# A change to a kernel

A Trainium2 kernel in raw Bass. Each change is traced through the code before it is run; then its result is given, and at the end why.

## The inputs

From the reference program:

~~~python
D_MODEL = 1024
BATCH = 1
SEQ = 512
DEPTH = 2
GRID_W = 64
CTX_LEN = 256
HEAD_DIM = 64
A_HEADS = 8
A_KV_HEADS = 2
C_HEADS = 8
C_KV_HEADS = 2
WINDOW = 128
BLOCK = 128
BRANCH_WIDTH = A_HEADS * HEAD_DIM
B_WIDTH = BRANCH_WIDTH
CONV_W = 3
N_BRANCH = 3
N_MOD = 6
ROPE_THETA = 10000.0
PEER_HEADS = 8
N_KEYS = 128
N_EXPERTS = N_KEYS * N_KEYS
PEER_TOPK = 16
PEER_QDIM = 256
PEER_BLOCK = 128
IN_COLS = (A_HEADS + 2 * A_KV_HEADS + C_HEADS + 2 * C_KV_HEADS) * HEAD_DIM + 3 * B_WIDTH + N_BRANCH * D_MODEL
DEEPNORM_ALPHA = (2 * DEPTH) ** 0.25
DEEPNORM_BETA = (8 * DEPTH) ** -0.25
LN_EPS = 1e-6
RMS_EPS = 1e-6
NEG_INF = -1e30
ATTN_SCALE = HEAD_DIM ** -0.5
kernel_name = 'hybrid_dit_gqa_conv_swa_peer'
_drawn_inputs = setup_inputs
def setup_inputs(seed: int = 0) -> dict:
    key = jax.random.key(seed)
    ks = jax.random.split(key, 21)
    L = DEPTH
    D = D_MODEL
    def nrm(k, shape, scale):
        return jax.random.normal(k, shape, jnp.float32) * scale
    return {
        'x': nrm(ks[0], (BATCH, SEQ, D), 1.0),
        'c': nrm(ks[1], (BATCH, D), 1.0),
        'ctx': nrm(ks[2], (BATCH, CTX_LEN, D), 1.0),
        'c_ctx': nrm(ks[3], (D,), 1.0),
        'w_mod': nrm(ks[4], (L, D, N_MOD * D), 0.5 * D ** -0.5),
        'b_mod': nrm(ks[5], (L, N_MOD * D), 0.02),
        'w_in': nrm(ks[6], (L, D, IN_COLS), D ** -0.5),
        'q_norm': 1.0 + nrm(ks[7], (L, HEAD_DIM), 0.02),
        'k_norm': 1.0 + nrm(ks[8], (L, HEAD_DIM), 0.02),
        'conv_w': nrm(ks[9], (L, CONV_W, B_WIDTH), CONV_W ** -0.5),
        'sink': nrm(ks[10], (L, C_HEADS), 0.5),
        'w_branch': nrm(ks[11], (L, N_BRANCH, BRANCH_WIDTH, D), DEEPNORM_BETA * BRANCH_WIDTH ** -0.5),
        'w_out': nrm(ks[12], (L, D, D), DEEPNORM_BETA * D ** -0.5),
        'ln1_g': 1.0 + nrm(ks[13], (L, D), 0.02),
        'ln1_b': nrm(ks[14], (L, D), 0.02),
        'w_pq': nrm(ks[15], (L, D, PEER_HEADS * PEER_QDIM), D ** -0.5),
        'sub_keys': nrm(ks[16], (L, PEER_HEADS, 2, N_KEYS, PEER_QDIM // 2), (PEER_QDIM // 2) ** -0.5),
        'u_tab': nrm(ks[17], (L, N_EXPERTS, D), D ** -0.5),
        'v_tab': nrm(ks[18], (L, N_EXPERTS, D), DEEPNORM_BETA * PEER_HEADS ** -0.5),
        'ln2_g': 1.0 + nrm(ks[19], (L, D), 0.02),
        'ln2_b': nrm(ks[20], (L, D), 0.02),
    }
def setup_inputs(seed=0):
    import zlib
    import numpy as np
    out = dict(_drawn_inputs(seed))
    spreads = {}
    factors = {'ctx': 8.0, 'c_ctx': 7.128, 'b_mod': 7.952, 'q_norm': 8.0, 'k_norm': 8.0, 'sink': 64.0}
    for name, (base, spread) in spreads.items():
        noise = np.random.default_rng([zlib.crc32(name.encode()), seed]).standard_normal(out[name].shape)
        drawn = base * np.exp(spread * noise) if base else spread * noise
        out[name] = __import__('jax').numpy.asarray(drawn.astype(out[name].dtype))
    for name, factor in factors.items():
        out[name] = (out[name] * factor).astype(out[name].dtype)
    return out
~~~

## The kernel

This version passes the check below. Parts that the changes do not touch are left out, as marked.

~~~python
from contextlib import ExitStack
import concourse.bass as bass
from concourse import mybir
P = 128
D = 1024
KD = D // P
LAYERS = 2
LAT, CTX = 4, 2
TILES = LAT + CTX
TOK = TILES * P
HD = 64
HEADS = 8
KV = 2
BW = HEADS * HD
BC = BW // P
SCALE = HD ** -0.5
ALPHA = (2 * LAYERS) ** 0.25
EPS = 1e-6
NEG = -1e30
LOWEST = -3.4e38
PH = 8
TOPK = 16
NK = 128
EXPERTS = NK * NK
# ... lines 25 to 32 stand in the diff
COUNT = (TILES, LAT)
KEYS = [(0, (4, 5)), (0, (0, 1)), (0, (2, 3)), (1, (4, 5)), (1, (0, 1)), (1, (2,)), (1, (3,))]
LATE = 6
QUERIES = [(0, 4, False), (0, 0, False), (0, 2, True), (1, 0, False), (1, 2, True)]
CONVS = [(0, 4, 0, 256, 0), (0, 0, 0, 258, 0), (0, 2, 254, 258, 2), (1, 0, 0, 258, 0), (1, 2, 254, 258, 2)]
BRANCHES = (1, 2, 0)
GROUP_CHUNKS = ((0, 1, 2, 3, 4, 5), (0, 1, 2, 3, 4, 5), (0, 1, 2, 3)) * 2 + ((4, 5), (4, 5))
OPENING = (0, 3, 2, 5, 1, 4)
SPLIT = 6
SH1, SC1, G1, SH2, SC2, G2 = range(6)
MODS = 12
BY_PRODUCT = (0, 1, 2, 3) + tuple(range(MODS + 4, 2 * MODS))
BLOCKS = [(0, b) for b in range(16, 48)] + [(1, b) for b in range(16)]
GROUPS_BY_DOT = len(BLOCKS) // 4
ASKED_TOGETHER = ((4, 5), (8, 9))
ENDED_TOGETHER = ((4, 5), (8, 9))
TEAMS = ((0,), (1,), (2, 3), (4, 5), (6, 7), (8, 9))
F32 = mybir.dt.float32
U32 = mybir.dt.uint32
ALU = mybir.AluOpType
ACT = mybir.ActivationFunctionType
AX = mybir.AxisListType.X
T_G1, T_L1G, T_L1B, T_G2, T_L2G, T_L2B, NROWS = 0, 2, 3, 4, 6, 7, 8
E_G2, E_L2G, E_L2B = range(3)
ROWS = ((E_G2, T_G2 + 1, 0), (E_L2G, T_L2G, 0), (E_L2B, T_L2B, 0), (E_G2, T_G2, 0),
        (E_G2, T_G2, 1), (E_L2G, T_L2G, 1), (E_L2B, T_L2B, 1))
def rows_for_end(n):
    return 3 if n < 2 else 4 if n < 6 else 7
def asks(n):
    return all(n != second for _, second in ASKED_TOGETHER)
# ... lines 63 to 71 left out
def keys_job(j):
    tiles = KEYS[j][1]
    return ([[("xt", j, i)] for i in range(len(tiles))] + [[("kvp", j, part)] for part in range(4)] + [[("kvv", j)]]
            + [[("kvr", j, i)] for i in range(len(tiles))] + [[("kvt", j)]])
def queries_job(j):
    return ([[("qx", j)]] + [[("qp", j, 0, part)] for part in range(4)] + [[("qs", j), ("qp", j, 1, 0)]]
            + [[("qr", j, 0, 0), ("qp", j, 1, 1)], [("qr", j, 0, 1), ("qp", j, 1, 2)], [("qp", j, 1, 3)], [("qt", j, 0)]]
            + [[("qr", j, 1, 0)], [("qr", j, 1, 1)], [("qt", j, 1)]])
def conv_job(j):
    return [[("cv", j, st)] for st in range(16)]
def attention(pairs):
    out = [[] for _ in range(4 * len(pairs) + 3)]
    for i, (m, q) in enumerate(pairs):
        out[4 * i].append(("sc", m, q))
        for off, kind in ((0, "va"), (2, "yc")):
            if i:
                out[4 * i + off].append((kind,) + pairs[i - 1])
        for off, kind in ((1, "mx"), (2, "ex"), (3, "rs"), (3, "tp"), (3, "ev")):
            out[4 * i + off].append((kind, m, q))
    out[-3].append(("va",) + pairs[-1])
    out[-1].append(("yc",) + pairs[-1])
    return out
def near_part(*tiles, team=None):
    return [loads_of(*tiles, team=team)] + attention([(m, q) for m in tiles for q in range(4)])
def loads_of(*tiles, team=None):
    return [("iw", m) for m in tiles] + ([("in", team)] if team is not None else [])
# ... lines 98 to 101 left out
def merge_first(g):
    out = []
    tiles = TEAMS[g]
    for e in range(6):
        for part in GROUP_CHUNKS[e]:
            out.append([("gp", g, e, part)])
            if e % 3 and part == 1:
                out[-1] += [("ml", m, e - 1) for m in tiles]
            if part == 4:
                out[-1] += [("sg", m, e) for m in tiles]
        if e % 3 == 2:
            out[-1] += [("sg", m, e) for m in tiles]
    if g:
        out[-1].append(("iq", g))
    return out
# ... lines 117 to 128 left out
def merge_last(m):
    out = [[("ga", m, 0, 0)], [("ga", m, 0, 1)], [("ga", m, 1, 0), ("mk", m, 0)], [("ga", m, 1, 1)],
           [("mt", m, 0), ("mk", m, 1)], [("wo", m, 0)], [("wo", m, 1)], [("mt", m, 1), ("wo", m, 2)]]
    out += [[("wo", m, 3)], [("wo", m, 4)], [("rw", m, 0), ("wo", m, 5)], [("wo", m, 6)], [("rc", m), ("wo", m, 7)]]
    return out + [[("on", m, 0)], [("rw", m, 1), ("on", m, 1)]] + [[("on", m, st)] for st in range(2, 7)]
def merge_last_of_two(a, b):
    out = [[("ga", a, 0, 0)], [("ga", a, 0, 1)], [("ga", a, 1, 0), ("mk", a, 0), ("mk", b, 0)], [("ga", a, 1, 1)],
# ... lines 136 to 139 left out
def opening():
    out = [[("xp", 0, 0)], [("xp", 0, 1)]] + modulations(range(4)) + [[("xt", 0, 0)], [("xt", 0, 1)]]
    cv = iter(conv_job(0))
    keys, asked = keys_job(0), queries_job(0)
# ... lines 144 to 149 left out
    out += [conv(), [("qt", 0, 0)], conv(("qr", 0, 1, 0)), conv(("qr", 0, 1, 1)), [("qt", 0, 1)]] + list(cv)
    beside = merge_opening()
    beside[0] = [("iw", 0), ("iq", 0)] + beside[0]
    beside[4] = [("in", 0)] + beside[4]
    near = attention([(0, q) for q in range(8)])
    for i in range(max(len(near), len(beside))):
        if i < len(beside):
            out.append(beside[i])
        if i < len(near):
            out.append(near[i])
    out += merge_last(0)
    long = [g for g in out if any(d[0] in ("kvp", "cv", "qp", "gp", "wo") for d in g)]
    for i in range(len(BLOCKS)):
        long[1 + i * (len(long) - 9) // len(BLOCKS)].append(("md", i))
    last = next(i for i, g in enumerate(out) if ("md", 31) in g)
    out[last].append(("tab", 0))
    return out
def modulations(which):
    which = list(which)
    return ([[("mod", b, 0)] + ([("mod", which[i - 1], 1)] if i else []) for i, b in enumerate(which)]
            + [[("mod", which[-1], 1)]])
def plan():
    out = []
    def alone(groups):
        for g in groups:
            out.append((None, list(g)))
    def spread_over(at, groups, lo, hi):
        for i, g in enumerate(groups):
            at.setdefault(lo + i * (hi - lo) // len(groups), []).extend(g)
# ... lines 179 to 185 stand in the diff
        return far + (merge_last(*tiles) if len(tiles) == 1 else merge_last_of_two(*tiles))
    alone(opening())
    lead(0)
    def hosted(n):
        at = {}
        def put(groups, lo, hi):
# ... lines 192 to 216 stand in the diff
            put(near_part(6)[1:], 90, 126)
        elif n == 5:
            put([[("tab", 1)]], 20, 21)
            put(keys_job(5) + conv_job(3), 42, 66)
            put([loads_of(7, team=4)], 66, 67)
            put(near_part(7)[1:] + merge_first(4), 70, 128)
# ... lines 223 to 236 stand in the diff
    for l in range(LAYERS):
        for S in range(P * COUNT[l] + BEHIND + 8):
            n = FIRST[l] + S // P
            at = hosted(n) if S % P == 0 and S // P < COUNT[l] else at if S % P else {}
            out.append(((l, S), at.get(S % P, [])))
        if l == 0:
            alone(keys_job(LATE) + attention_alone(SPLIT) + merge_last(SPLIT))
            lead(SPLIT)
    return out
ENDS = {"kvt": "kv", "on": "out", "turn": "turn", "hn": "hn", "row": "row", "tab": "tab", "sg": "sg", "ml": "ml", "mt": "mt",
        "ev": "ev", "yc": "yc", "mod": "mod", "qt": "q", "cv": "cv"}
LAST = {"on": 6, "mod": 1, "qt": 1, "cv": 15}
def stages_before(steps):
    count = dict.fromkeys(ENDS.values(), 0)
    out = {}
    for _, beside in steps:
        for d in beside:
            out[d] = dict(count)
            if d[0] in ENDS and (d[0] not in LAST or d[2] == LAST[d[0]]):
                count[ENDS[d[0]]] += 1
    return out
def number_among(steps):
    count, out = {}, {}
    for _, beside in steps:
        for d in beside:
            count[d[0]] = out[d] = count.get(d[0], 0) + 1
    return out
def chunk_counts(steps):
    used, n, product = {}, 0, 0
    for at, beside in steps:
        if at:
# ... lines 268 to 270 left out
            if k in (8, 9) and i + LEAD < PH * COUNT[l] and asks((j + LEAD) // PH):
                n += 1
                used["q", j + LEAD, k - 8] = n
        for d in beside:
# ... lines 275 to 278 left out
            elif d[0] in ("kvp", "qp", "gp", "ga", "wo") or d[0] == "cv" and d[2] % 4 < 3:
# ... lines 280 to 287 left out
def slots():
# ... lines 289 to 293 left out
        earlier = users.setdefault(slot, [])
# ... lines 295 to 298 left out
    for l in range(LAYERS):
        r0, n = P * FIRST[l], P * COUNT[l]
        for S in range(n + BEHIND):
            if S < n:
                u_at[r0 + S] = take("u", UR, ("dots_done", r0 + S + 1))
            if S >= BEHIND:
                row = r0 + S - BEHIND
                ring = "u" if S >= n and (S - n) % (UR + VR) >= VR else "v"
                v_at[row] = take(ring, UR if ring == "u" else VR, ("v_used", row + 1))
# ... lines 308 to 319 left out
    def wait_ge(self, name, n):
        if n > self.seen.get(name, 0):
            self.eng.wait_ge(self.sems[name], n)
            self.seen[name] = n
def hybrid_dit_peer(nc, x, ctx, cc, c_rows, w_mod, w_modt, b_mod, w_qkv, q_norm, k_norm, conv_w, sink, w_conv, w_gb,
                    w_out, ln, w_pq, sub_keys, u_tab, v_tab, rope_c, rope_s, out):
    with ExitStack() as stack:
# ... lines 327 to 337 left out
        hn = sb("hn", [P, D])
# ... lines 339 to 392 left out
        idxf = sb("idxf", [P, 2, PAIR])
# ... lines 394 to 462 left out
        def far_bank(m, hf):
            return 5 + 2 * hf if len(ended_with(m)) == 1 else 4 + 2 * hf + place_ended(m)
        def turned_bank(m, hf):
            return 4 + hf if len(ended_with(m)) == 1 else 4 + 2 * hf + place_ended(m)
# ... lines 467 to 473 left out
        ps = stack.enter_context(nc.psum_tensor("ps", [P, 8 * BW], F32))
        def bank(b, lo=0, hi=BW):
# ... lines 476 to 485 left out
        s = {n: sem(n) for n in (
# ... lines 487 to 490 left out
            "m_evac m_done mt_mm mT_done y_read var_m std_m x_mid ht_mm hT_done hn_done keys_in "
            "qT_copied sc_mm sc_copied top_done exp_done idx_done gate_done it_mm it_done dots_done gelu_done "
            "coef_done ct_mm spread_done v_used f_read var_e std_e x_new x_out v_chain a_chain").split()}
# ... lines 494 to 502 left out
        PLAN = plan()
# ... lines 504 to 509 left out
        BEFORE = stages_before(PLAN)
        READ = {m: n + 1 for n, m in enumerate(d[1] for _, beside in PLAN for d in beside if d[0] == "on" and d[2] == 0)}
# ... lines 512 to 531 left out
        def mod_number(b):
            return BY_PRODUCT.index(b)
# ... lines 534 to 558 left out
        def _(sp):
# ... lines 560 to 569 left out
            def turned_left(d):
                w.wait_ge("w_used", USED["product", d])
                for k in range(BEFORE[d]["kv"]):
                    if kept(k):
                        w.wait_ge(f"xsp{k}", 16 * len(KEYS[k][1]))
            def step(d):
# ... lines 576 to 586 left out
                elif kind == "qx" and QUERIES[d[1]][2]:
                    l = QUERIES[d[1]][0]
                    w.wait_ge("x_mid", BEFORE[d]["out"])
# ... lines 590 to 599 left out
                elif kind == "iw":
                    m = d[1]
                    l, t = ORDER[m]
                    c = BEFORE[d]
# ... lines 604 to 609 left out
                elif kind == "in":
                    c = BEFORE[d]
# ... lines 612 to 632 left out
                elif kind == "ga":
# ... lines 634 to 636 left out
                elif kind == "lead":
                    l, jj, st = d[1:]
                    if st == 0:
                        if jj == 0:
# ... lines 641 to 643 left out
                        for part in range(2):
                            wpq_chunk(PH * FIRST[l] + jj, part)
# ... lines 646 to 648 left out
            for at, (peer, steps) in enumerate(PLAN):
                if peer:
                    l, S = peer
                    i, k = divmod(S, TOPK)
                    j, end = PH * FIRST[l] + i, PH * (FIRST[l] + COUNT[l])
                    if j + LEAD < end and k in (8, 9) and asks((j + LEAD) // PH):
                        wpq_chunk(j + LEAD, k - 8)
# ... lines 656 to 674 left out
        def _(pool):
# ... lines 676 to 702 left out
            def gather_u(row):
                j, k = divmod(row, TOPK)
                w.wait_ge("idx_done", j + 1)
                before = U_AT[row][3]
# ... lines 707 to 709 left out
                u, landed, _ = held(U_AT[row])
# ... lines 711 to 713 left out
            def gather_v(row):
                pair, at = divmod(row, PAIR)
                w.wait_ge("it_done", pair + 1)
                before = V_AT[row][3]
# ... lines 718 to 720 left out
                v, landed, _ = held(V_AT[row])
# ... lines 722 to 732 left out
        def _(pe):
            w = Waits(pe, s)
            ring = [0]
            far_count = [0]
            pe.wait_ge(s["ident_made"], 2)
            def chunk():
                c = ring[0]
                ring[0] += 1
                pe.wait_ge(w_in[c % NS], 16 * (c // NS + 1))
                return wring[:, c % NS, :]
            def mm(o, lhsT, rhs, first=True, last=True):
                return nc.tensor.matmul(o, lhsT, rhs, start=first, stop=last, skip_group_check=True)
            def turn(o, src):
                return nc.tensor.transpose(o, src, ident[:])
            def free_banks(d):
                c = BEFORE[d]
                w.wait_ge("kT_done", c["kv"])
                w.wait_ge("qTc_done", c["q"])
                w.wait_ge("yb_done", 4 * c["cv"])
                w.wait_ge("x_mid", c["out"])
                w.wait_ge("hT_done", c["turn"])
                w.wait_ge("hn_done", c["hn"])
                w.wait_ge("mod_done", c["mod"])
                w.wait_ge("row_done", c["row"])
                w.wait_ge("pts_done", c["ev"])
                w.wait_ge("yT_done", c["yc"])
                w.wait_ge("sg_done", c["sg"])
                w.wait_ge("m_evac", c["ml"])
                w.wait_ge("mT_done", c["mt"])
            def mod(b, st):
                l, e = divmod(b, MODS)
# ... lines 764 to 770 stand in the diff
                    for part in range(4):
                        src = chunk().rearrange("p (a b) -> p a b", b=BW)
                        for a in range(2):
                            k = 2 * part + a
                            for c in range(4):
                                m = mm(bank(base + e % 2)[32 * c:32 * c + 32, 0:P], csilu[:, k, :],
                                       src[:, a, c * P:(c + 1) * P], k == 0, k == KD - 1)
                        m.then_inc(s["w_used"], 1)
                else:
                    w.wait_ge("mod_copied", n + 1)
                    w.wait_ge("mod_done", n - 1)
                    turn(bank(base + 2 + e % 2, 0, P), msb[:, e % 2, :]).then_inc(s["mod_tr"], 1)
            def to_all(b, l, r):
                w.wait_ge("cols_done", l + 1)
                for k in range(KD):
                    m = mm(bank(b + k // 4, k % 4 * P, (k % 4 + 1) * P), cols[:, l, k, r:r + 1].to_broadcast([P, P]), ident[:])
                return m
            def row(r):
                _, at, l = ROWS[r]
                free_banks(("row", r))
                to_all(4 + 2 * (r % 2), l, at).then_inc(s["row_mm"], 1)
            def mixer_rows(m, part):
                l, t = ORDER[m]
                if part == 0:
                    w.wait_ge("mT_done", DONE["mt", ended_with(m)[-1], 1])
                    k = to_all(4, l, T_G1 + int(t >= LAT))
                else:
                    w.wait_ge("y_read", max(READ[k] for k in ended_with(m)))
                    to_all(6, l, T_L1G)
                    k = to_all(4, l, T_L1B)
                k.then_inc(s["rb_mm"], 1)
            def turned(j, i):
# ... lines 803 to 813 left out
                for k in range(KD):
                    m = turn(bank(b + k // 4, k % 4 * P, (k % 4 + 1) * P), x_all[:, tiles[i], k * P:(k + 1) * P])
# ... lines 816 to 824 left out
            def turn_keys(j):
                w.wait_ge("rk_done", XT_BEFORE[j + 1])
                w.wait_ge("v_copied", j + 1)
                for i in range(len(KEYS[j][1])):
                    for br in range(2):
                        src = rkl[:, br * P:(br + 1) * P] if j == LATE else rk[:, i, br * P:(br + 1) * P]
                        m = turn(bank(4, (2 * br + i) * P, (2 * br + i + 1) * P), src)
# ... lines 832 to 845 left out
            def turn_queries(j, br):
                w.wait_ge("rqc_done" if br else "rqa_done", 2 * j + 2)
                for i in range(2):
                    for k in range(BC):
                        m = turn(bank(4 + 2 * br + i, k * P, (k + 1) * P), rq[:, i, k * P:(k + 1) * P])
# ... lines 851 to 869 left out
            def scores(m, q):
# ... lines 871 to 881 left out
                if at:
                    w.wait_ge("f_read", FIRST[1])
                    w.wait_ge("spread_done", PH * FIRST[1] // 2)
                    w.wait_ge("sc_copied", PH * FIRST[1])
# ... lines 886 to 903 left out
            def turn_p(m, q):
# ... lines 905 to 909 left out
                for half in range(2):
                    w.wait_ge("p_done", 3 * a + half + 1)
                    for b in range(len(near)):
                        k = turn(bank(b0 + 2 * half, b * P, (b + 1) * P), p_[:, half, b * P:(b + 1) * P])
                k.then_inc(s["pt_mm"], 1)
                w.wait_ge("p_done", 3 * a + 3)
                for half in range(2):
                    for b in range(len(far)):
                        o = (len(near) + b) * P
                        k = turn(bank(b0 + 1, (2 * half + b) * P, (2 * half + b + 1) * P), p_[:, half, o:o + P])
# ... lines 920 to 938 left out
                k.then_inc(s["pv_mm"], 1)
            def merge(g, e, part):
                tiles = TEAMS[g]
                branch = BRANCHES[e % 3]
                if (e, part) == (0, 0) and g:
                    free_banks(("gp", g, e, part))
                    w.wait_ge("t_in", 16 * tiles[-1])
                elif (e, part) == (0, 0):
                    w.wait_ge("yb_done", 4)
                elif (e, part) == (3, 0) and g:
                    free_banks(("gp", g, e, part))
                elif (e, part) == (OPENING[4], 4) and not g:
                    w.wait_ge("yT_done", DONE["yc", 0, 3])
                elif (e, part) == (0, 4):
                    w.wait_ge("y_in", 16 * (tiles[-1] + 1))
                src = chunk().rearrange("p (a b) -> p a b", b=BW)
                for i, m in enumerate(tiles):
                    b = merge_bank(m, e)
                    if part == 0:
                        if gates_before(m, e) is not None:
                            w.wait_ge("sg_done", DONE["sg", m, gates_before(m, e)])
                    elif part == 4 and group_before(m, e) is not None:
                        w.wait_ge("m_evac", DONE["ml", m, group_before(m, e)])
                    for a in range(2):
                        if part < 4:
                            k = 2 * part + a
                            x_ = mm(bank(b), xTt[i][:, k, :] if m else xTg[:, k, 0:P], src[:, a, :], k == 0, k == KD - 1)
                        else:
                            k = 2 * (part - 4) + a
                            x_ = mm(bank(b + 1), (conv_of(m) if branch == 1 else ynear[i])[:, k, :], src[:, a, :], k == 0, k == BC - 1)
                x_.then_inc(s["w_used"], 1)
            def merge_far(m, hf, part):
                if part == 0:
                    w.wait_ge("pts_done", DONE["ev", ended_with(m)[-1], 7])
                    w.wait_ge("yT_done", DONE["yc", ended_with(m)[-1], 7])
                src = chunk().rearrange("p (a b) -> p a b", b=BW)
                for each in ended_with(m):
                    for a in range(2):
                        k = 2 * part + a
                        x_ = mm(bank(far_bank(each, hf)), far_of(each)[:, k, :], src[:, a, :], k == 0, k == BC - 1)
                x_.then_inc(s["w_used"], 1)
            def turn_m(m, hf):
                w.wait_ge("m_done", DONE["mk", m, hf])
                for k in range(4):
                    x_ = turn(bank(turned_bank(m, hf), k * P, (k + 1) * P), gate_sums(m)[:, (4 * hf + k) * P:(4 * hf + k + 1) * P])
                x_.then_inc(s["mt_mm"], 1)
            def project_out(m, k):
                src = chunk()
                together = ended_with(m)
                w.wait_ge("m_done", DONE["mk", together[-1], 1])
                if len(together) == 1:
                    w.wait_ge("mT_done", DONE["mt", m, k // 4])
                else:
                    w.wait_ge("mT_done", DONE["mt", together[-1], 1])
                    w.wait_ge("g1_copied", DONE["rc", m])
                for i, each in enumerate(together):
                    for half in range(2):
                        x_ = mm(bank(out_bank(each) + half), mT[i][:, k, :], src[:, half * BW:(half + 1) * BW], k == 0, k == KD - 1)
                x_.then_inc(s["w_used"], 1)
            def turn_h(n):
                t = ORDER[n][1]
                free_banks(("turn", n))
                w.wait_ge("x_mid", n + 1)
                w.wait_ge("mT_done", DONE["mt", n, 1])
                for k in range(KD):
                    m = turn(bank(4 + k // 4, k % 4 * P, (k % 4 + 1) * P), x_all[:, t, k * P:(k + 1) * P])
                m.then_inc(s["ht_mm"], 1)
            def turn_back(n):
                free_banks(("hn", n))
                w.wait_ge("hT_done", n + 1)
                for k in range(KD):
                    m = turn(bank(4 + k // 4, k % 4 * P, (k % 4 + 1) * P), hT[:, k, int(not asks(n)), :])
# ... lines 1011 to 1023 left out
            def key_scores(j):
# ... lines 1025 to 1027 left out
                w.wait_ge("sc_copied", j)
# ... lines 1029 to 1031 left out
                m.then_inc(s["sc_mm"], 1)
            def by_picks(o, src, name):
                for c in range(4):
                    m = mm(bank(3, o, o + PAIR)[32 * c:32 * c + 32, :], src,
                           ident[:].rearrange("p (i c) -> p c i", c=4)[:, c, :])
                m.then_inc(s[name], 1)
            def four_sums(row):
                pair = row // PAIR
                n = row // P
                w.wait_ge("spread_done", pair + 1)
                if row % P == 0:
                    w.wait_ge("f_read", n)
                    if n == SPLIT:
                        w.wait_ge("pts_done", DONE["ev", SPLIT, 7])
                for r in range(row, row + 4):
                    _, landed, n16 = held(V_AT[r])
                    pe.wait_ge(landed, n16)
                for half in range(2):
                    for r in range(row, row + 4):
                        at = r % PAIR
                        g, i8 = at % 4, at // 4
                        opens = r % P < 4
                        m = mm(bank(half)[32 * g:32 * g + 32, :], spread[:, pair % 2, 8 * g + i8, :],
                               held(V_AT[r])[0][:, half * BW:(half + 1) * BW], opens, True)
                        if half:
                            m.then_inc(s["v_used"], 1)
            def peer(l, S):
                i, k = divmod(S, TOPK)
                j, end = PH * FIRST[l] + i, PH * (FIRST[l] + COUNT[l])
# ... lines 1061 to 1072 stand in the diff
                    w.wait_ge("it_done", j // 2)
                    w.wait_ge("sc_copied", min(j + LEAD, end))
                    by_picks(2 * P + PAIR, coef[:, (j // 2 - 1) % 2, :], "ct_mm")
                if j + LEAD < end:
                    if k in (8, 9) and asks((j + LEAD) // PH):
                        query(j + LEAD, k - 8)
                    elif k == 13:
# ... lines 1080 to 1085 stand in the diff
                for d in steps:
                    kind, job = d[0], d[1:]
                    if kind == "mod":
                        mod(*job)
                    elif kind == "row":
                        row(*job)
                    elif kind == "rw":
                        mixer_rows(*job)
                    elif kind == "xp" or kind == "xt" and job[0]:
                        turned(*job)
                    elif kind == "kvp":
                        keys_product(*job)
                    elif kind == "kvt":
                        turn_keys(*job)
                    elif kind == "qp":
                        queries_product(*job)
                    elif kind == "qt":
                        turn_queries(*job)
                    elif kind == "cv":
                        conv(*job)
                    elif kind == "sc":
                        scores(*job)
                    elif kind == "tp":
                        turn_p(*job)
                    elif kind == "va":
                        values(*job)
                    elif kind == "gp":
                        merge(*job)
                    elif kind == "ga":
# ... lines 1115 to 1119 left out
                    elif kind == "turn":
                        turn_h(*job)
                    elif kind == "hn":
# ... lines 1123 to 1131 left out
        def _(act):
# ... lines 1133 to 1137 left out
            def mod(b, st):
                l, e = divmod(b, MODS)
# ... lines 1140 to 1146 left out
            def row(r):
# ... lines 1148 to 1192 left out
            def queries_out(j, br):
                l, t0, _ = QUERIES[j]
                if br == 0:
# ... lines 1196 to 1198 left out
                    for k in range(BEFORE["qt", j, 0]["cv"]):
# ... lines 1200 to 1222 left out
            def exponentials(m, q):
# ... lines 1224 to 1232 left out
                if q == 0:
                    for k in range(BEFORE["ex", m, q]["q"]):
                        w.wait_ge(f"qsp{k}", 32)
                    for k in range(BEFORE["ex", m, q]["cv"]):
# ... lines 1237 to 1283 left out
            def turned_m(m, hf):
                w.wait_ge("mt_mm", DONE["mt", m, hf])
                nc.scalar.copy(flat(mT[place_ended(m)][:, 4 * hf:4 * hf + 4, :]), bank(turned_bank(m, hf))).then_inc(s["mT_done"], 1)
# ... lines 1287 to 1304 left out
            def copy_qT(j):
                n, h = divmod(j, PH)
                w.wait_ge("w_used", USED["q", j, 1])
                w.wait_ge("sc_mm", j)
                got = bank(2).rearrange("p (a b) -> p a b", b=2 * P)
                m = nc.scalar.copy(qT_sb[:], got[:, :, 0:P])
                second = asked_with(n)
                if second is not None:
                    w.wait_ge("sc_mm", max(PH * (s_ + 1) for _, s_ in ((0, -1),) + ASKED_TOGETHER if s_ < n))
                    m = nc.scalar.copy(q_kept[:, h, :].rearrange("p (a b) -> p a b", b=P), got[:, :, P:2 * P])
                m.then_inc(s["qT_copied"], 1)
            def copy_scores(j):
                w.wait_ge("sc_mm", j + 1)
                w.wait_ge("top_done", j - 1)
                nc.scalar.copy(flat(sc[j % 2]), bank(3, 0, 2 * P)).then_inc(s["sc_copied"], 1)
            def exp_top(j):
                w.wait_ge("top_done", j + 1)
                nc.scalar.activation(te[:], top[:], ACT.Exp, bias=ntop[:], accum_out=tsum[:, 0:1]).then_inc(s["exp_done"], 1)
            def gelu(j):
                w.wait_ge("dots_done", TOPK * (j + 1))
                w.wait_ge("coef_done", j)
                nc.scalar.activation(gl[:], dots[:, j % 2, :], ACT.Gelu).then_inc(s["gelu_done"], 1)
            def peer(l, S):
                i, k = divmod(S, TOPK)
                j, heads = PH * FIRST[l] + i, PH * COUNT[l]
                if k == 0 and 0 < i <= heads:
                    gelu(j - 1)
                if i + LEAD < heads:
                    if k == 11 and asks((j + LEAD) // PH):
# ... lines 1334 to 1340 stand in the diff
                    nc.scalar.activation(sd_e[:, 1:2], sd_e[:, 0:1], ACT.Sqrt).then_inc(s["std_e"], 1)
            def lead(l, jj, st):
                j = PH * FIRST[l] + jj
                if st == 1:
                    copy_qT(j)
                elif st == 2:
                    copy_scores(j)
                elif st == 3:
                    exp_top(j)
            for at, steps in PLAN:
                if at:
                    peer(*at)
                for d in steps:
                    kind, job = d[0], d[1:]
                    if kind == "mod":
                        mod(*job)
                    elif kind == "row":
                        row(*job)
                    elif kind == "xt":
                        turned(*job)
                    elif kind == "kvv":
                        values_out(*job)
                    elif kind == "kvt":
                        keys_out(*job)
                    elif kind == "qs":
                        query_roots(*job)
                    elif kind == "qt":
                        queries_out(*job)
                    elif kind == "cv":
# ... lines 1370 to 1382 left out
                    elif kind == "turn":
# ... lines 1384 to 1387 left out
        def _(dve):
# ... lines 1389 to 1402 left out
            def mod(b, st):
                if st == 0:
                    return
                l, e = divmod(b, MODS)
# ... lines 1407 to 1525 left out
            def conv(j, st):
# ... lines 1527 to 1531 left out
                if st == 0:
                    w.wait_ge("tqc_mm", BEFORE["cv", j, 0]["q"])
# ... lines 1534 to 1550 left out
                elif u == 3:
# ... lines 1552 to 1554 left out
                    elif j:
                        for k in range(BEFORE["cv", j, st]["q"]):
# ... lines 1557 to 1607 left out
            def make_table(l):
                if l:
                    w.wait_ge("mod_done", len(BY_PRODUCT))
# ... lines 1611 to 1631 left out
            def merged_far(m, hf):
                o = gate_sums(m)[:, hf * BW:(hf + 1) * BW]
                kept_gates = far_gates(m)[:, hf * BW:(hf + 1) * BW]
                w.wait_ge("sg_done", DONE["sg", m, 5])
                w.wait_ge("w_used", USED["ga", ended_with(m)[0], hf, 1])
                ch.wait()
                ch.inc(v.tensor_tensor(kept_gates, kept_gates, bank(far_bank(m, hf)), ALU.mult))
                ch.wait()
                v.tensor_tensor(o, o, kept_gates, ALU.add).then_inc(s["m_done"], 1)
                w.wait_ge("m_done", DONE["mk", m, hf])
# ... lines 1642 to 1682 left out
            def tile_begins(n):
                w.wait_ge("hn_mm", n + 1)
                w.wait_ge("dots_done", P * n)
                v.tensor_copy(hn[:], ps[:, 4 * BW:6 * BW]).then_inc(s["hn_done"], 1)
                w.wait_ge("hn_done", n + 1)
            def dot(row):
                j, k = divmod(row, TOPK)
                u, landed, n16 = held(U_AT[row])
                dve.wait_ge(landed, n16)
                w.wait_ge("gelu_done", j - 1)
                v.tensor_tensor_reduce(u, u, hn[:], 1.0, 0.0, ALU.mult, ALU.add,
                                       dots[:, j % 2, k:k + 1]).then_inc(s["dots_done"], 1)
            def coefficients(j):
# ... lines 1696 to 1698 left out
                w.wait_ge("ct_mm", j // 2 - 1)
                v.tensor_tensor(coef[:, j // 2 % 2, j % 2 * TOPK:(j % 2 + 1) * TOPK], gl[:], gates[:, at:at + TOPK], ALU.mult
                                ).then_inc(s["coef_done"], 1)
            def route_step(j, k):
# ... lines 1703 to 1707 left out
                if k == 0:
                    w.wait_ge("sc_copied", j + 1)
# ... lines 1710 to 1763 left out
                elif k == 14:
                    ch.wait()
                    w.wait_ge("it_mm", j // 2 - 1)
                    ch.inc(v.tensor_reduce(sel[:].rearrange("p a k -> p (a k)"), eq, AX, ALU.add))
                    ch.wait()
                    ch.inc(v.scalar_tensor_tensor(out=idxf[:, j // 2 % 2, j % 2 * TOPK:(j % 2 + 1) * TOPK], in0=sel[:, 0, :],
                                                  scalar=float(NK), in1=sel[:, 1, :], op0=ALU.mult, op1=ALU.add))
                elif k == 15:
                    ch.wait()
                    v.tensor_scalar(idx[:, at:at + TOPK], idxf[:, j // 2 % 2, j % 2 * TOPK:(j % 2 + 1) * TOPK],
                                    float(l * EXPERTS), None, ALU.add).then_inc(s["idx_done"], 1)
# ... lines 1775 to 1778 left out
            def turn_picks(pair):
                w.wait_ge("it_mm", pair + 1)
                w.wait_ge("v_used", PAIR * (pair - 2))
                v.tensor_scalar(idxT[:, pair % 3, :], bank(3, 2 * P, 2 * P + PAIR), float(ORDER[pair // 4][0] * EXPERTS), None,
                                ALU.add).then_inc(s["it_done"], 1)
            def spread_pair(pair):
                w.wait_ge("ct_mm", pair + 1)
                w.wait_ge("v_used", PAIR * (pair - 1))
                c4 = bank(3, 2 * P + PAIR, 2 * P + 2 * PAIR)
                o = spread[:, pair % 2].rearrange("p i n -> p (i n)").rearrange("p (i n) -> p i n", n=32)
                for g in range(4):
                    x_ = v.tensor_tensor(o[:, 8 * g:8 * g + 8, :], over(c4[:, 8 * g:8 * g + 8], 32), pick_mask[:], ALU.mult)
                    if g < 3:
                        ch.inc(x_)
                x_.then_inc(s["spread_done"], 1)
            def ends(n, k):
                l, t = ORDER[n]
                xt = x_all[:, t, :]
                if k == 4:
                    w.wait_ge("v_used", P * (n + 1))
                    w.wait_ge("row_done", rows_for_end(n))
                    ch.inc(v.tensor_tensor(ps[:, 0:D], ps[:, 0:D], rows[:, E_G2, :], ALU.mult))
                elif k == 5:
                    ch.wait()
                    v.scalar_tensor_tensor(out=xt, in0=xt, scalar=ALPHA, in1=ps[:, 0:D], op0=ALU.mult, op1=ALU.add
                                           ).then_inc(s["f_read"], 1)
                    w.wait_ge("f_read", n + 1)
                    norm_stats(xt, 1)
                elif k == 6:
                    norm_var(sd_e, "var_e", 1)
                elif k == 7:
                    w.wait_ge("std_e", n + 1)
                    norm_apply(sd_e, xt, 1)
                elif k == 8:
                    ch.wait()
                    ch.inc(v.tensor_tensor(xt, xt, rows[:, E_L2G, :], ALU.mult))
                elif k == 9:
                    ch.wait()
                    v.tensor_tensor(xt, xt, rows[:, E_L2B, :], ALU.add).then_inc(s["x_new"], 1)
                    w.wait_ge("x_new", n + 1)
            def peer(l, S):
                i, k = divmod(S, TOPK)
                j, heads = PH * FIRST[l] + i, PH * COUNT[l]
                if i < heads:
                    if i % PH == 0 and k == 0:
                        tile_begins(j // PH)
# ... lines 1825 to 1839 stand in the diff
                j = PH * FIRST[l] + jj
                if st == 3:
                    for k in range(10):
                        route_step(j, k)
                elif st == 4:
                    for k in range(10, TOPK):
                        route_step(j, k)
            dve.wait_ge(s["small_in"], 160)
            ch.inc(v.tensor_scalar(nsink[:], sinks[:], -1.0, None, ALU.mult))
            ch.wait()
            for at, steps in PLAN:
                if at:
                    peer(*at)
                for d in steps:
                    kind, job = d[0], d[1:]
                    if kind == "mod":
                        mod(*job)
                    elif kind == "md":
                        block_dot(*job)
                    elif kind == "kvv":
                        key_squares(*job)
                    elif kind == "kvr":
                        keys_ready(*job)
                    elif kind == "qs":
                        query_squares(*job)
                    elif kind == "qr":
                        queries_ready(*job)
                    elif kind == "cv":
                        conv(*job)
# ... lines 1869 to 1884 left out
def _rope_tables():
    import numpy as np
    quarter = HD // 4
    row = np.repeat(np.arange(LAT * P // 64), 64)
    col = np.tile(np.arange(64), LAT * P // 64)
    inv = np.power(np.float32(10000.0), -np.arange(quarter, dtype=np.float32) / np.float32(quarter)).astype(np.float32)
    ang = (np.stack([row, col], -1).astype(np.float32)[..., None] * inv).astype(np.float32)
# ... lines 1892 to 1896 left out
def kernel(x, c, ctx, c_ctx, w_mod, b_mod, w_in, q_norm, k_norm, conv_w, sink, w_branch, w_out, ln1_g, ln1_b,
# ... lines 1898 to 1909 left out
    chunked = np.stack([two_chunks(w_mod[..., e * BW:(e + 1) * BW], BW) for e in range(MODS)], 1)
    a["w_mod"] = np.stack([chunked[divmod(e, MODS)] for e in BY_PRODUCT])
# ... lines 1912 to 1924 left out
    pieces = [(i, hf, chunks) for chunks, (hf, i) in zip(GROUP_CHUNKS, [(hf, i) for hf in range(2) for i in BRANCHES] + [(0, 0), (1, 0)])]
    a["w_gb"] = np.concatenate([np.concatenate([two_chunks(gate[:, :, i, hf], BW), two_chunks(branch[:, i, :, hf], BW)], 1)[:, list(chunks)]
                                for i, hf, chunks in pieces], 1)
# ... lines 1928 to 1942 left out
~~~

## The check

Each version is built for the chip and then run in the instruction-level simulator with its race detector on. The run must end, and the outputs must be finite and agree with the reference within bounds. A version can fail by a data race, a semaphore race, a deadlock, NaN or inf, wrong values, a read of memory that it has not written, or a refusal by the build. The simulator fills memory that was never written with NaN and refuses most reads of bytes that still belong to an earlier tile.

## Change 1, to the kernel above

~~~diff
--- before.py
+++ after.py
@@ -25,8 +25,8 @@
 PAIR = 2 * TOPK
 UR, VR = 6, 8
 NS = 5
-LEAD = 3
-LAG = 2
+LEAD = 2
+LAG = 1
 BEHIND = 36
 ORDER = [(0, 4), (0, 5), (0, 0), (0, 1), (0, 2), (0, 3), (1, 0), (1, 1), (1, 2), (1, 3)]
 FIRST = (0, TILES)
@@ -179,7 +179,7 @@
     def lead(n):
         l = ORDER[n][0]
         alone([[("turn", n)], [("hn", n)]])
-        for jj, st in ((0, 0), (0, 1), (0, 2), (1, 0), (0, 3), (1, 1), (1, 2), (0, 4), (2, 0), (1, 3), (2, 1), (2, 2), (1, 4)):
+        for jj, st in ((0, 0), (0, 1), (0, 2), (1, 0), (0, 3), (1, 1), (1, 2), (0, 4)):
             alone([[("lead", l, jj, st)]])
     def ending(*tiles):
         far = attention([(m, q) for m in tiles for q in range(4, 8)])
@@ -192,25 +192,29 @@
             spread_over(at, groups, lo, hi)
         if n == 0:
             put(near_part(1, team=1) + merge_first(1) + ending(1), 0, 62)
-            put(keys_job(1), 62, 74)
-            put([[("turn", 1)], [("row", 0)], [("row", 1)], [("row", 2)]], 74, 78)
-            put(keys_job(2) + queries_job(1) + conv_job(1), 78, 126)
+            put(keys_job(1) + keys_job(2), 62, 82)
+            put(queries_job(1), 82, 96)
+            put([[("turn", 1)], [("row", 0)], [("row", 1)], [("row", 2)]], 96, 100)
+            put(conv_job(1), 100, 126)
         elif n == 1:
-            put(near_part(2, 3, team=2) + merge_first(2) + ending(2), 0, 84)
-            put([[("turn", 2)]], 84, 85)
-            put(ending(3), 86, 126)
+            put(near_part(2, 3, team=2) + merge_first(2) + ending(2), 0, 96)
+            put([[("turn", 2)]], 97, 98)
+            put(attention([(3, q) for q in range(4, 8)]), 99, 126)
         elif n == 2:
-            put(queries_job(2)[0:1], 0, 1)
-            put(queries_job(2)[1:] + conv_job(2), 3, 34)
-            put([loads_of(4, 5, team=3)], 34, 35)
-            put(near_part(4, 5)[1:], 36, 74)
-            put([[("turn", 3)], [("row", 3)]], 74, 76)
-            put(merge_first(3), 78, 126)
+            put(merge_last(3), 0, 16)
+            put(queries_job(2)[0:1], 16, 17)
+            put(queries_job(2)[1:] + conv_job(2), 19, 46)
+            put([loads_of(4, 5, team=3)], 46, 47)
+            put(near_part(4, 5)[1:], 48, 78)
+            put(merge_first(3)[0:16], 78, 94)
+            put([[("turn", 3)], [("row", 3)]], 95, 97)
+            put(merge_first(3)[16:], 98, 126)
         elif n == 3:
             put(ending(4, 5), 0, 66)
             put(keys_job(3), 66, 82)
-            put([[("turn", 4)], [("turn", 5)]], 82, 85)
-            put(modulations(BY_PRODUCT[4:]), 84, 126)
+            put(modulations(BY_PRODUCT[4:6]), 83, 92)
+            put([[("turn", 4)], [("turn", 5)]], 93, 96)
+            put(modulations(BY_PRODUCT[6:]), 98, 126)
         elif n == 4:
             put(keys_job(4) + queries_job(3), 46, 80)
             put([loads_of(6)], 80, 81)
@@ -223,14 +227,15 @@
         elif n == 6:
             put(ending(7), 0, 30)
             put(queries_job(4)[0:1], 30, 31)
-            put(queries_job(4)[1:] + conv_job(4), 34, 70)
-            put([loads_of(8, 9, team=5)], 70, 71)
-            put([[("turn", 7)], [("row", 4)], [("row", 5)], [("row", 6)]], 74, 78)
-            put(near_part(8, 9)[1:] + merge_first(5)[0:16], 78, 126)
+            put(queries_job(4)[1:] + conv_job(4), 33, 62)
+            put([loads_of(8, 9, team=5)], 62, 63)
+            put(near_part(8, 9)[1:], 64, 94)
+            put([[("turn", 7)], [("row", 4)], [("row", 5)], [("row", 6)]], 95, 99)
+            put(merge_first(5)[0:16], 100, 126)
         elif n == 7:
-            put(merge_first(5)[16:], 0, 28)
-            put(ending(8, 9), 28, 82)
-            put([[("turn", 8)], [("turn", 9)]], 82, 85)
+            put(merge_first(5)[16:], 0, 26)
+            put(ending(8, 9), 26, 92)
+            put([[("turn", 8)], [("turn", 9)]], 94, 97)
         if n + 1 < FIRST[ORDER[n][0]] + COUNT[ORDER[n][0]]:
             put([[("hn", n + 1)]], 127, 128)
         return at
@@ -764,7 +769,7 @@
                 base = 4 * l
                 n = mod_number(b)
                 if st == 0:
-                    if b == MODS + 4:
+                    if b in (MODS + 4, MODS + 6):
                         free_banks(("mod", b, st))
                     w.wait_ge("c_silu", 2)
                     w.wait_ge("mod_copied", n - 1)
@@ -1061,12 +1066,6 @@
                 row = S - BEHIND
                 if 0 <= row < P * COUNT[l] and row % 4 == 3:
                     four_sums(P * FIRST[l] + row - 3)
-                if k == 1 and j % 2 == 0 and j < end:
-                    w.wait_ge("idx_done", j + 2)
-                    w.wait_ge("spread_done", j // 2 - 1)
-                    w.wait_ge("it_done", j // 2)
-                    w.wait_ge("sc_copied", min(j + LEAD, end))
-                    by_picks(2 * P, idxf[:, j // 2 % 2, :], "it_mm")
                 if k == 2 and j % 2 == 0 and i >= 2 and j <= end:
                     w.wait_ge("coef_done", j)
                     w.wait_ge("spread_done", j // 2 - 1)
@@ -1080,6 +1079,12 @@
                         w.wait_ge("it_done", j // 2 + 1)
                         w.wait_ge("spread_done", j // 2)
                         key_scores(j + LEAD)
+                if k == 10 and j % 2 == 0 and j < end:
+                    w.wait_ge("idx_done", j + 2)
+                    w.wait_ge("spread_done", j // 2)
+                    w.wait_ge("it_done", j // 2)
+                    w.wait_ge("sc_copied", min(j + LEAD, end))
+                    by_picks(2 * P, idxf[:, j // 2 % 2, :], "it_mm")
             for at, steps in PLAN:
                 if at:
                     peer(*at)
@@ -1334,7 +1339,7 @@
                         copy_qT(j + LEAD)
                     elif k == 14:
                         copy_scores(j + LEAD)
-                if i + LAG < heads and k == 11:
+                if i + LAG < heads and k == 5:
                     exp_top(j + LAG)
                 if i % PH == 2 and i > PH and k == 6:
                     w.wait_ge("var_e", FIRST[l] + i // PH)
@@ -1825,15 +1830,13 @@
                     dot(P * FIRST[l] + S)
                 if k == 1 and 0 < i <= heads:
                     coefficients(j - 1)
-                if k == 3 and j % 2 == 0:
-                    if 2 <= i <= heads:
-                        w.wait_ge("ct_mm", j // 2)
-                    if i < heads:
-                        turn_picks(j // 2)
-                    if 2 <= i <= heads:
-                        spread_pair(j // 2 - 1)
-                if i + LAG < heads:
-                    route_step(j + LAG, k)
+                if k == 3 and j % 2 == 0 and 2 <= i <= heads:
+                    spread_pair(j // 2 - 1)
+                if k == 10 and j % 2 == 0 and i < heads:
+                    turn_picks(j // 2)
+                if i + LAG < heads and k < TOPK // 2:
+                    route_step(j + LAG, 2 * k)
+                    route_step(j + LAG, 2 * k + 1)
                 if i % PH == 2 and i > PH and 4 <= k <= 9:
                     ends(j // PH - 1, k)
             def lead(l, jj, st):
~~~

### Trace

**Step 1. The hunks, in order.**
- `LEAD` 3→2, `LAG` 2→1: distances between query, scores, routing and dots.
- `lead`: head 2 and the routing of head 1 dropped from the opening sequence.
- `hosted` n=0..3: keys, queries, turn, rows, conv, attention, `merge_last(3)`, `merge_first(3)` and the modulations move. PSUM banks 4–7 and the `wring` order are touched.
- n=6, 7: the same kind of move.
- PE `mod`: `free_banks` also at `MODS + 6`.
- PE `peer`: the `it_mm` product goes from k=1 to k=10, with `spread_done` j//2 instead of j//2-1 (bank 3).
- ACT: `exp_top` at k=5.
- DVE: `turn_picks` at k=10, its `ct_mm` wait removed; two route steps per k.

**Step 2. Lead and routing.** Do the heads arrive in time? The lead gives scores for heads 0 and 1 and routing for head 0. Slot 0 routes head 1: step 0 waits `sc_copied` 2, which the lead supplied. In a middle slot j, `copy_scores(j+2)` at k=14 waits `top_done` j+1, so head j has left `sc[j%2]`; it was routed in slot j-1. Consecutive route steps already occur in `for k in range(10): route_step(j, k)`, so pairing them is a form the code already runs. `exp_top` at k=5 follows route steps 0–9 (k≤4), the same split as lead stages 3 and 4. The last routed head is heads-1, in slot heads-2. No cycle appears here.

**Step 3. Bank 3.** Can the moved `it_mm` product meet a reader? At even j, k=10, PE waits `idx_done` j+2 (head j+1 ends route step 15 at k=7), `spread_done` j//2 (`spread_pair(j//2-1)` at k=3), `it_done` j//2 and `sc_copied` min(j+2, end), whose last copy is slot j-1, k=14. All earlier readers of bank 3 are covered. `turn_picks` waits `it_mm` pair+1; `key_scores` at k=13 waits `it_done` j//2+1. The removed `ct_mm` wait stood for a product at k=2 beside a read at k=3; now `spread_pair`, earlier on the same DVE queue, waits `ct_mm` pair+1 before `turn_picks` starts. For j=48, the count 24 comes from slot i=48, k=3 of layer 0. `idxf` half p%2 is rewritten after `it_mm` p-1, so pair p-2 has been read. This part closes.

**Step 4. Picks for the gathers.** `turn_picks` finishes near S=32p+10. `four_sums` first needs pair p's rows at S=32p+39, and the ring `v` has 8 rows, so a gather is wanted near 32p+28. The Pool loop that issues the gathers is left out; the margin is nevertheless 18 steps.

**Step 5. `turn` against queries.** The last query of a tile is now head 7 in slot 5, k=9, S%P=89. The next tile's first query is slot 6, k=8, S%P=104. The turns stand at 96 (n=0), 97 (n=1), 95 (n=2), 93 and 94 (n=3), 95 (n=6), 94 and 95 (n=7). Every one lies inside 90..103.

**Step 6. Modulations.** `BY_PRODUCT[4:6]` is 16, 17 and `[6:]` begins with 18, which is `MODS + 6`. The turns between them use banks 4 and 5, and block 18 calls `free_banks`, which waits `hT_done`. In the other direction `turn_h` calls `free_banks`, whose `mod_done` count includes block 17's stage 1 at step 89. Closed.

**Step 7. Split merge.** Groups 0–15 of `merge_first(3)` are 6+6+4 chunks, so item 16 is (3,0), where `elif (e, part) == (3, 0) and g: free_banks(...)` stands. The turn and row between call `free_banks` too, with `sg` and `ml` counts. `row` 3 at step 96 comes after `ends(1)` (host 2, steps 36–41) and before `ends(2)`.

**Step 8. n=0 conv after rows.** `conv_job(1)` now follows `row` 0–2 directly, and the rows fill banks 4–7. The PE body of `conv` is left out, so whether it waits for `row_done` cannot be read; no verdict rests on it.

**Step 9. The start of host 2.** `put(merge_last(3), 0, 16)` has 20 groups; group 0, `("ga", 3, 0, 0)`, falls at 0 + 0*16//20 = 0. What precedes it on PE? Host 1 ends with `put([[("hn", n + 1)]], 127, 128)`, i.e. `turn_back(2)`, whose `bank(4 + k // 4, ...)` fills banks 4 and 5. Their reader is DVE in `tile_begins(2)`: `v.tensor_copy(hn[:], ps[:, 4 * BW:6 * BW])` with `.then_inc(s["hn_done"], 1)`, at S=256, behind `w.wait_ge("dots_done", P * n)`, all 256 dots.

What does PE wait for between? `peer(0, 256)` has k=0 and row 220, 220%4=0, so no `four_sums`, no query, nothing. Then `merge_far(3, 0, 0)` waits `pts_done` of `("ev", 3, 7)`, `yT_done` of `("yc", 3, 7)`, and in `chunk()` the weight DMA. The attention of tile 3 was placed in host 1, 99–126, before the `hn`, so both counts can be met before the copy. No `free_banks`, no `hn_done`.

Which bank? `ENDED_TOGETHER` holds (4,5) and (8,9), so tile 3 ends alone and `far_bank(3, 0)` = 5 + 2*0 = 5. The matmul writes bank 5 with `first` set, on all 128 partitions, exactly the upper half of the data DVE is about to copy.

**Step 10. Could something order it indirectly?** The weight DMA is held by ring places, which PE frees through `w_used`; the printed SP code for `ga` is partly left out, yet its chunk carries weights and has no visible tie to `hn`. Earlier, `ending(3)` put attention groups before the `ga`, and the `hn` came after all of them. The other hosts open differently: n=7 begins with `merge_first(5)[16:]`, guarded at (3,0); n=3 and n=6 begin with attention. Only host 2 opens with an unguarded `ga`.

The Trainium skill's PSUM page says the hardware does not arbitrate: a TensorE write and a VectorE read in one bank and quadrant at once raise a collision, and semaphores must guard by bank. Engines are synchronised only by semaphores, so PE's write and DVE's read are unordered.

**Step 11. Weighing.** Deadlock is not seen, since all waits look backward. The bank-5 write is ordered neither before nor after DVE's copy of `hn` for tile 2, and PE is likely to arrive first, giving also wrong `hn` columns 512–1023. The race detector should report the unordered pair before any output is compared. The unseen conv waits rank second. The forecast is a data race in PSUM bank 5 at the start of host 2.

Verdict before the run: it fails with a data race (chance of passing: 6 in 100).

### Result

The version failed with a data race.

~~~text
PsumBankConflict: PSUM bank conflict (core 0): DVE READ(ps) and the earlier PE WRITE(ps) both use PSUM bank 5, partitions 0-31, and nothing orders them: the earlier instruction is PE instruction #2476 and engine DVE is only synchronized with PE instructions through #2472.
Prior Instruction I-15144 :  PE Matmult out=[dt.float32@ps_set+2560:[[4096, 128], [1, 512]]] in=[dt.float32@wring_set+2560:[[5120, 128], [1, 512]], dt.float32@arena_set+4480:[[9216, 128], [1, 128]]] start_tensor_calc=False stop_tensor_calc=True tile_size=(128, 128) tile_position=(0, 0)  update:S[w_used]++1
Current Instruction I-28785 : DVE TensorCopy wait:S[dots_done]>=256 out=[dt.float32@hn_set:[[1024, 128], [1, 1024]]] in=[dt.float32@ps_set+2048:[[4096, 128], [1, 1024]]]  update:S[hn_done]++1
~~~

## Trying a fix

Step 9 found this: Matmult #2476 is the first `ga` of tile 3, writing bank 5; DVE, synchronized through #2472, reads `hn` at `dots_done` 256. `merge_far` needs the planned `hn_done`. Step 8's conv after rows rests on left-out lines; a `row_done` wait orders it in any case.

~~~diff
--- before.py
+++ after.py
@@ -975,4 +975,5 @@
             def merge_far(m, hf, part):
                 if part == 0:
+                    w.wait_ge("hn_done", BEFORE["ga", m, hf, part]["hn"])
                     w.wait_ge("pts_done", DONE["ev", ended_with(m)[-1], 7])
                     w.wait_ge("yT_done", DONE["yc", ended_with(m)[-1], 7])
@@ -1108,4 +1109,5 @@
                         turn_queries(*job)
                     elif kind == "cv":
+                        w.wait_ge("row_done", BEFORE[d]["row"])
                         conv(*job)
                     elif kind == "sc":
~~~

At tile 3's first `ga` the plan holds three `hn` stages, so PE now waits `hn_done` 3, after the copy of banks 4 and 5. DVE reaches `tile_begins(2)` in the same slot before its side work, so no wait looks forward. The `row_done` waits also count only earlier stages. The remaining risk is a second conflict hidden behind this one, in moved work whose waits stand in left-out lines. Chance of passing: 66 in 100.

The patched version passed the check.

The run confirms that the `hn_done` wait orders the reported pair, in simulation, not on a chip. It cures that fault and gives up `ga` overlapping the `hn` copy. The `row_done` wait guesses at left-out `conv` lines, was not tested alone and is likely more order than needed. "the first `ga` of tile 3" is wrong: `start_tensor_calc=False` with stop set marks the last matmul of `("ga", 3, 0, 1)`.

## Why change 1 failed

By the message and the Trainium skill's PSUM page, two engines on one bank and quadrant need a semaphore. Before the change the plan put tile 3's `ga` before `hn`, and `free_banks` in `turn_back` waited `x_mid`. A chip could be harmed: sums landing before the copy replace `hn` columns 512–1023, and overlapping accesses collide; only a copy that happens to finish first is unharmed.

The trace in hindsight. The forecast before the change was right, and step 9 decided it. Step 8 (the body of `conv`) and the weight DMA in step 10 rested on left-out lines. The result settles the second: no ring order reached DVE. On the first, the patched version adds a `row_done` wait of its own before `conv`, so its pass cannot tell whether the left-out body had one; but the failing run, without that wait, had already passed host 0's `conv_job(1)` after the rows with no report. The pass showed no further fault in the moves that steps 2 to 7 trace, for the simulator only.

To carry over. When a schedule moves a PE job to just after a product whose reader is a later step on another engine, check that the job is ordered after that reader if it writes the same PSUM bank and quadrant: by that reader's semaphore, or by one that is raised only after the read. A guard that plan order formerly supplied is lost silently.
